# A change to a kernel

A Trainium2 kernel in raw Bass for eight cores. Each change is traced through the code before it is run; then its result is given, and at the end why.

## The inputs

From the reference program:

~~~python
D_MODEL = 2048
BATCH = 4
SEQ = 4096
DEPTH = 1
HEAD_DIM = 64
ATTN_WIDTH = D_MODEL // 2
CONV_WIDTH_CH = D_MODEL - ATTN_WIDTH
N_Q_HEADS = ATTN_WIDTH // HEAD_DIM
N_KV_HEADS = 4
GROUP = N_Q_HEADS // N_KV_HEADS
KV_WIDTH = N_KV_HEADS * HEAD_DIM
N_CONV_GROUPS = CONV_WIDTH_CH // HEAD_DIM
CONV_WIDTH = 3
WINDOW = 128
ROT_DIM = HEAD_DIM // 4
ROPE_THETA = 500000.0
D_FF = ((8 * D_MODEL // 3 + 255) // 256) * 256
IN_WIDTH = ATTN_WIDTH + 2 * KV_WIDTH + 3 * CONV_WIDTH_CH
SPLITS = [ATTN_WIDTH,
          ATTN_WIDTH + KV_WIDTH,
          ATTN_WIDTH + 2 * KV_WIDTH,
          ATTN_WIDTH + 2 * KV_WIDTH + CONV_WIDTH_CH,
          ATTN_WIDTH + 2 * KV_WIDTH + 2 * CONV_WIDTH_CH]
ATTN_SCALE = HEAD_DIM ** -0.5
DEEPNORM_ALPHA = (2 * DEPTH) ** 0.25
DEEPNORM_BETA = (8 * DEPTH) ** -0.25
LN_EPS = 1e-5
RMS_EPS = 1e-6
kernel_name = "hymba_conv_swa_sink_deepnorm_layer"
def setup_inputs(seed: int = 0) -> dict:
    key = jax.random.key(seed)
    ks = jax.random.split(key, 16)
    f32 = jnp.float32
    x = jax.random.normal(ks[0], (BATCH, SEQ, D_MODEL), f32)
    offset = jax.random.randint(ks[1], (BATCH, 1), 0, 1024, dtype=jnp.int32)
    positions = (offset + jnp.arange(SEQ, dtype=jnp.int32)[None, :]).astype(jnp.int32)
    w_in = jax.random.normal(ks[2], (DEPTH, D_MODEL, IN_WIDTH), f32) * D_MODEL ** -0.5
    conv_w = jax.random.normal(ks[3], (DEPTH, CONV_WIDTH, CONV_WIDTH_CH), f32) * CONV_WIDTH ** -0.5
    sinks = jax.random.normal(ks[4], (DEPTH, N_Q_HEADS), f32) * 0.5
    g_attn = 1.0 + 0.02 * jax.random.normal(ks[5], (DEPTH, ATTN_WIDTH), f32)
    g_conv = 1.0 + 0.02 * jax.random.normal(ks[6], (DEPTH, CONV_WIDTH_CH), f32)
    w_out = jax.random.normal(ks[7], (DEPTH, D_MODEL, D_MODEL), f32) * (DEEPNORM_BETA * D_MODEL ** -0.5)
    ln1_g = 1.0 + 0.02 * jax.random.normal(ks[8], (DEPTH, D_MODEL), f32)
    ln1_b = 0.02 * jax.random.normal(ks[9], (DEPTH, D_MODEL), f32)
    w_gate = jax.random.normal(ks[10], (DEPTH, D_MODEL, D_FF), f32) * D_MODEL ** -0.5
    w_up = jax.random.normal(ks[11], (DEPTH, D_MODEL, D_FF), f32) * D_MODEL ** -0.5
    w_down = jax.random.normal(ks[12], (DEPTH, D_FF, D_MODEL), f32) * (DEEPNORM_BETA * D_FF ** -0.5)
    ln2_g = 1.0 + 0.02 * jax.random.normal(ks[13], (DEPTH, D_MODEL), f32)
    ln2_b = 0.02 * jax.random.normal(ks[14], (DEPTH, D_MODEL), f32)
    return {"x": x, "positions": positions, "w_in": w_in, "conv_w": conv_w,
            "sinks": sinks, "g_attn": g_attn, "g_conv": g_conv, "w_out": w_out,
            "ln1_g": ln1_g, "ln1_b": ln1_b, "w_gate": w_gate, "w_up": w_up,
            "w_down": w_down, "ln2_g": ln2_g, "ln2_b": ln2_b}
~~~

## The kernel

This version passes the check below. Parts that the changes do not touch are left out, as marked.

~~~python
import numpy as np
import ml_dtypes
import concourse.bass as bass
import concourse.mybir as mybir
from concourse.bass_utils import run_bass_kernel_spmd
F32 = mybir.dt.float32
BF16 = mybir.dt.bfloat16
I32 = mybir.dt.int32
U8 = mybir.dt.uint8
ALU = mybir.AluOpType
AF = mybir.ActivationFunctionType
AX = mybir.AxisListType
D = 2048
DFF = 5632
NTILE = 17
TOK = NTILE * 128
ALPHA = 2.0 ** 0.25
ATTN_SCALE = 0.125
LN_EPS = 1e-5
RMS_EPS = 1e-6
TWO_PI = 6.283185307179586
C1 = 6.28125
C2 = float(np.float32(TWO_PI - C1))
C3 = float(np.float32(TWO_PI - C1 - C2))
NWS = 3
GRAN = 256
def _dsize(dt):
    return {F32: 4, BF16: 2, I32: 4, U8: 1}[dt]
class Op:
    __slots__ = ("eng", "fn", "r", "w", "dma", "inc", "seq")
    def __init__(self, eng, fn, r, w, dma):
        self.eng, self.fn, self.r, self.w, self.dma = eng, fn, r, w, dma
        self.inc = False
        self.seq = 0
class Prog:
    def __init__(self, nc):
        self.nc = nc
        self.ops = []
        self.E = {"pe": nc.tensor, "act": nc.scalar, "dve": nc.vector, "pool": nc.gpsimd, "sp": nc.sync}
    def add(self, eng, fn, r=(), w=(), dma=None):
        rk, wk = {}, {}
        for x in r:
            for k in (x.res if isinstance(x, View) else (x,)):
                rk[k] = True
                if isinstance(k, tuple) and k[0] == "ps":
                    wk[k] = True
        for x in w:
            for k in (x.res if isinstance(x, View) else (x,)):
                wk[k] = True
        self.ops.append(Op(eng, fn, tuple(rk), tuple(wk), dma))
    def emit(self, final_wait_eng="sp"):
# ... lines 52 to 100 left out
        def sem_of(op):
            key = ("dma", op.dma) if op.dma is not None else op.eng
            if key not in sems:
                sems[key] = nc.alloc_semaphore(f"s{len(sems)}")
            return sems[key]
# ... lines 106 to 126 left out
        for key, v in cnt.items():
            if isinstance(key, tuple) and key[0] == "dma":
                fe.wait_ge(sems[key], v)
        self.stats = dict(n_ops=n, n_wait=nwait, n_sems=len(sems))
class View:
    __slots__ = ("ap", "res")
    def __init__(self, ap, res):
        self.ap, self.res = ap, res
def build():
    nc = bass.Bass("TRN2", target_bir_lowering=False)
    pr = Prog(nc)
    def din(name, shape, dt):
        return nc.dram_tensor(name, list(shape), dt, kind="ExternalInput")
# ... lines 140 to 142 left out
    w_qkv = din("w_qkv", [3, 128, 8192], F32)
    w_cbu = din("w_cbu", [8, 128, 6144], F32)
    w_out = din("w_out", [4, 128, 8192], F32)
# ... lines 146 to 148 left out
    gattn_d = din("gattn", [1, 1024], F32)
    ln1g_d = din("ln1g", [1, D], F32)
    ln1b_d = din("ln1b", [1, D], F32)
# ... lines 152 to 155 left out
    out_c = nc.dram_tensor("out_c", [2048, D], F32, kind="ExternalOutput")
    h1_d = nc.dram_tensor("h1_scr", [2048, D], F32, kind="Internal")
    h1T_d = nc.dram_tensor("h1T_scr", [4, 128, 8192], BF16, kind="Internal")
    total = int(nc.sbuf_bytes_remaining) - 64
    slab = nc.alloc_sbuf_tensor("slab", [128, total], U8)
    base = int(nc.lookup_mloc(slab).addr)
    addr = {}
    class Region:
        def __init__(self, lo, hi):
            self.o, self.hi = lo, hi
        def sb(self, name, free, dt):
            al = GRAN if free * _dsize(dt) >= 1024 else 32
            self.o = (self.o + al - 1) // al * al
            h = nc.alloc_sbuf_tensor_at(name, [128, free], dt, offset=base + self.o)
            addr[id(h)] = (self.o, _dsize(dt))
            self.o += free * _dsize(dt)
            assert self.o <= self.hi, (name, self.o, self.hi)
            return h
    R = Region(0, total)
    ident = R.sb("ident", 128, BF16)
    small = R.sb("small", 224, F32)
    wsl = [R.sb(f"w{i}", 8192, BF16) for i in range(NWS)]
    body = R.o
    A = Region(body, total)
    KT = A.sb("KT", 2 * TOK, BF16)
    Vt = A.sb("Vt", NTILE * 260, BF16)
    xT = A.sb("xT", 4 * 2048, BF16)
    a_first = A.o
    qtok = [A.sb(f"qtok{i}", 1024, BF16) for i in range(4)]
    ktok = [A.sb(f"ktok{i}", 256, BF16) for i in range(4)]
    ropeA = [A.sb(f"ropeA{i}", 128, F32) for i in range(2)]
    ropeB = [A.sb(f"ropeB{i}", 128, F32) for i in range(2)]
    qT = A.sb("qT", 8 * 512, BF16)
    mT = A.sb("mT", 16 * 512, BF16)
    gattn = A.sb("gattn", 1024, F32)
    ones = A.sb("ones", 128, BF16)
    masks = A.sb("masks", 512, BF16)
    cf = A.sb("cf", 64, F32)
    expsink = A.sb("expsink", 16, F32)
    cosT = A.sb("cosT", NTILE * 8, F32)
    snT = A.sb("snT", NTILE * 16, F32)
    zh = A.sb("zh", 16, F32)
    xhz = A.sb("xhz", 32, BF16)
    xpA = A.sb("xpA", 2048, F32)
    junk = A.sb("junk", 512, BF16)
    lngb = A.sb("lngb", 2 * 2048, F32)
    xpQ = Region(addr[id(qtok[0])][0], total).sb("xpQ", 2048, F32)
    assert addr[id(qtok[3])][0] == addr[id(qtok[0])][0] + 3 * 2048
    xpT = Region(addr[id(qT)][0], total).sb("xpT", 2048, F32)
    s_lo = A.o
    rows = [A.sb(f"rows{i}", 2048, F32) for i in range(4)]
    h1b = [A.sb(f"h1b{i}", 2048, BF16) for i in range(2)]
    h1Ts = A.sb("h1Ts", 16 * 512, BF16)
    s_hi = A.o
    S = Region(s_lo, s_hi)
    usb = [S.sb(f"usb{i}", 512, F32) for i in range(2)]
    zc = [S.sb(f"zc{i}", 514, F32) for i in range(2)]
    ybuf = [S.sb(f"y{i}", 512, F32) for i in range(2)]
    sq = [S.sb(f"sq{i}", 512, BF16) for i in range(2)]
    obuf = S.sb("obuf", 8 * 512, F32)
    rstd_c = S.sb("rstd_c", 512, F32)
    pT = [S.sb(f"pT{i}", 1024, BF16) for i in range(4)]
    atok = [S.sb(f"atok{i}", 1024, F32) for i in range(2)]
    mtok = [S.sb(f"mtok{i}", 1024, BF16) for i in range(2)]
    xTh = Region(s_hi - 4096 - 32, s_hi).sb("xTh", 2048, BF16)
    P0 = Region(s_lo, s_hi)
    posi = P0.sb("posi", NTILE, I32)
    posf = P0.sb("posf", NTILE, F32)
    NA = NTILE * 8
    alo, ang, kf, rr, rc, mm_ = [P0.sb(n, NA, F32) for n in ("alo", "ang", "kf", "rr", "rc", "mm_")]
    ki = P0.sb("ki", NA, I32)
    F = Region(body, total)
    h1T = F.sb("h1T", 2 * 8192, BF16)
    assert F.o <= a_first, (F.o, a_first)
    sg = F.sb("sg", 512, F32)
    actT = F.sb("actT", 22 * 1024, BF16)
    lngb2 = F.sb("lngb2", 2 * 2048, F32)
    rows2 = [F.sb(f"rowsf{i}", 2048, F32) for i in range(8)]
    ps = nc.alloc_psum_tensor("ps", [128, 8 * 512], F32)
    psb = ps.bitcast(BF16)
    psid = {id(ps): 4, id(psb): 2}
    cache = {}
    def V(t, off, dims, p0=0, npart=128):
        dims = [list(x) for x in dims]
        key = (id(t), off, tuple(map(tuple, dims)))
        res = cache.get(key)
        if res is None:
            starts = [off]
            for st, c in dims[:-1]:
                starts = [s + st * i for s in starts for i in range(c)]
            st, c = dims[-1]
            lo_, hi_ = min(0, st * (c - 1)), max(0, st * (c - 1))
            out = {}
            if id(t) in psid:
                z = psid[id(t)]
                for s in starts:
                    for b in range((s + lo_) * z // 2048, (s + hi_) * z // 2048 + 1):
                        out[("ps", b)] = True
            else:
                a0, z = addr[id(t)]
                for s in starts:
                    for g in range((a0 + (s + lo_) * z) // GRAN, (a0 + (s + hi_ + 1) * z - 1) // GRAN + 1):
                        out[g] = True
            res = cache[key] = tuple(out)
        Fr = t.shape[1]
        return View(bass.AP(t, p0 * Fr + off, [[Fr, npart]] + dims), res)
    def DAP(t, off, dims):
        return bass.AP(t, off, [list(x) for x in dims])
    def PS(b, off=0, n=512):
        return V(ps, b * 512 + off, [[1, n]])
    def sm(o, n=1):
        return V(small, o, [[1, n]])
    def mm(out, lhsT, rhs, start, stop):
        pr.add("pe", lambda e: e.matmul(out.ap, lhsT=lhsT.ap, rhs=rhs.ap, start=start, stop=stop), r=[lhsT, rhs], w=[out])
    def transpose(out, in_):
        idv = V(ident, 0, [[1, 128]])
        pr.add("pe", lambda e: e.transpose(out=out.ap, in_=in_.ap, identity=idv.ap), r=[in_, idv], w=[out])
    def act(out, in_, func, scale=1.0, bias=None, accum=None):
        kw = {}
        r, w = [in_], [out]
        if isinstance(scale, View):
            r.append(scale)
            kw["scale"] = scale.ap
        elif scale != 1.0:
            kw["scale"] = scale
        if bias is not None:
            r.append(bias)
            kw["bias"] = bias.ap
        if accum is not None:
            w.append(accum)
            kw["accum_out"] = accum.ap
        pr.add("act", lambda e: e.activation(out=out.ap, in_=in_.ap, func=func, **kw), r=r, w=w)
    def acopy(out, in_):
        pr.add("act", lambda e: e.copy(out=out.ap, in_=in_.ap), r=[in_], w=[out])
    def tt(out, in0, in1, op):
        pr.add("dve", lambda e: e.tensor_tensor(out=out.ap, in0=in0.ap, in1=in1.ap, op=op), r=[in0, in1], w=[out])
    def ts(out, in0, s1, s2, op0, op1=None):
        r = [in0] + [s for s in (s1, s2) if isinstance(s, View)]
        g = lambda s: s.ap if isinstance(s, View) else s
        if op1 is None:
            pr.add("dve", lambda e: e.tensor_scalar(out=out.ap, in0=in0.ap, scalar1=g(s1), scalar2=None, op0=op0), r=r, w=[out])
        else:
            pr.add("dve", lambda e: e.tensor_scalar(out=out.ap, in0=in0.ap, scalar1=g(s1), scalar2=g(s2), op0=op0, op1=op1), r=r, w=[out])
    def stt(out, in0, s, in1, op0, op1, accum=None):
        r = [in0, in1] + ([s] if isinstance(s, View) else [])
        w = [out] + ([accum] if accum is not None else [])
        sv = s.ap if isinstance(s, View) else s
        kw = {"accum_out": accum.ap} if accum is not None else {}
        pr.add("dve", lambda e: e.scalar_tensor_tensor(out=out.ap, in0=in0.ap, scalar=sv, in1=in1.ap, op0=op0, op1=op1, **kw), r=r, w=w)
    def dcopy(out, in_):
        pr.add("dve", lambda e: e.tensor_copy(out=out.ap, in_=in_.ap), r=[in_], w=[out])
    def memset(out, val):
        pr.add("dve", lambda e: e.memset(out.ap, val), w=[out])
    def load(eng, out, src, key, r=()):
        pr.add(eng, lambda e: e.dma_start(out=out.ap, in_=src), r=r, w=[out], dma=key)
    def store(dst, in_, key, w=()):
        pr.add("sp", lambda e: e.dma_start(out=dst, in_=in_.ap), r=[in_], w=w, dma=key)
    sm_next = [0]
    def smalloc(n=1):
        o = sm_next[0]
        sm_next[0] += n
        assert sm_next[0] <= 224
        return o
    ws_i = [0]
    def next_ws():
        s = ws_i[0] % NWS
        ws_i[0] += 1
        return s
    def wload(src, n):
        s = next_ws()
        load("pool", V(wsl[s], 0, [[1, n]]), src, ("w", s, 0))
        return s
    def wload2(src):
        s = next_ws()
        for h in range(2):
            load("pool", V(wsl[s], h * 4096, [[1, 4096]]), src[:, h * 4096:(h + 1) * 4096], ("w", s, h))
        return s
    def xload(tile):
        if tile == 0:
            load("pool", V(xTh, 0, [[1, 2048]]), xT_c[0, :, :], ("xTh",))
        else:
            i = (tile - 1) % 4
            load("pool", V(xT, i * 2048, [[1, 2048]]), xT_c[tile, :, :], ("xT", i))
    full = lambda t, n: V(t, 0, [[1, n]])
    load("sp", full(posi, NTILE), pos_c.ap(), ("c", "posi"))
    load("sp", full(cf, 64), cf_d.ap(), ("c", "cf"))
    load("sp", full(ident, 128), ident_d.ap(), ("c", "ident"))
    load("sp", full(masks, 512), mask_d.ap(), ("c", "masks"))
    s_kv = next_ws()
    xload(0)
    for i_ in range(4):
        load("pool", V(wsl[s_kv], i_ * 2048, [[1, 2048]]), w_qkv[2, :, i_ * 2048:(i_ + 1) * 2048], ("wkv", i_))
    for t_ in range(1, 5):
        xload(t_)
    memset(full(ones, 128), 1.0)
    memset(V(Vt, 64, [[65, NTILE * 4]]), 1.0)
    EPS_RMS, EPS_LN = sm(smalloc()), sm(smalloc())
    memset(EPS_RMS, RMS_EPS)
    memset(EPS_LN, LN_EPS)
    a1 = lambda t: full(t, NA)
    dcopy(full(posf, NTILE), full(posi, NTILE))
    bcp = V(posf, 0, [[1, NTILE], [0, 8]])
    tt(V(ang, 0, [[8, NTILE], [1, 8]]), bcp, V(cf, 0, [[0, NTILE], [1, 8]]), ALU.mult)
    tt(V(alo, 0, [[8, NTILE], [1, 8]]), bcp, V(cf, 8, [[0, NTILE], [1, 8]]), ALU.mult)
    ts(a1(kf), a1(ang), 1.0 / TWO_PI, None, ALU.mult)
    dcopy(a1(ki), a1(kf))
    dcopy(a1(kf), a1(ki))
    stt(a1(rr), a1(kf), -C1, a1(ang), ALU.mult, ALU.add)
    stt(a1(rr), a1(kf), -C2, a1(rr), ALU.mult, ALU.add)
    stt(a1(rr), a1(kf), -C3, a1(rr), ALU.mult, ALU.add)
    tt(a1(rr), a1(rr), a1(alo), ALU.add)
    def wrap(t):
        ts(a1(mm_), a1(t), float(np.pi), -TWO_PI, ALU.is_gt, ALU.mult)
        tt(a1(t), a1(t), a1(mm_), ALU.add)
        ts(a1(mm_), a1(t), -float(np.pi), TWO_PI, ALU.is_lt, ALU.mult)
        tt(a1(t), a1(t), a1(mm_), ALU.add)
        ts(a1(t), a1(t), 3.1415925, -3.1415925, ALU.min, ALU.max)
# ... lines 373 to 379 left out
    act(full(expsink, 16), V(cf, 48, [[1, 16]]), AF.Exp)
    def ln_stats(o):
        def s1():
            pr.add("dve", lambda e: e.tensor_reduce(out=V(small, o + 8, [[1, 2]]).ap, in_=V(small, o, [[4, 2], [1, 4]]).ap, op=ALU.add, axis=AX.X), r=[sm(o, 8)], w=[sm(o + 8, 2)])
            ts(sm(o + 10), sm(o + 8), -1.0 / D, None, ALU.mult)
            tt(sm(o + 11), sm(o + 10), sm(o + 10), ALU.mult)
            stt(sm(o + 11), sm(o + 9), 1.0 / D, sm(o + 11), ALU.mult, ALU.subtract)
            act(sm(o + 12), sm(o + 11), AF.Ln, bias=EPS_LN)
            act(sm(o + 13), sm(o + 12), AF.Exp, scale=-0.5)
        return s1
    def ln_apply(row, o, gb, half=None):
        lo, n = (0, 2048) if half is None else (half * 1024, 1024)
        def s2():
            rv = V(row, lo, [[1, n]])
            stt(rv, rv, sm(o + 10), V(gb, lo, [[1, n]]), ALU.add, ALU.mult)
            stt(rv, rv, sm(o + 13), V(gb, 2048 + lo, [[1, n]]), ALU.mult, ALU.add)
        return s2
    ln1_o = [smalloc(14) for _ in range(4)]
    att_o = smalloc(2 * 8 + 4 * 3)
    def ln1_tail(p, t, banks):
        hb = h1b[t % 2]
        def cast():
            store(h1_d[(4 * p + t) * 128:(4 * p + t + 1) * 128, :], full(rows[t], 2048), ("h1", t), w=[("dh1", 4 * p + t)])
            acopy(full(hb, 2048), full(rows[t], 2048))
        def tr():
            b0, b1 = (nb8(), nb8()) if p == 3 else banks
            for c in range(16):
                b = b0 if c < 8 else b1
                transpose(V(psb, b * 1024 + (c % 8) * 128, [[1, 128]]), V(hb, c * 128, [[1, 128]]))
            acopy(V(h1Ts, t * 128, [[512, 8], [1, 128]]), V(psb, b0 * 1024, [[128, 8], [1, 128]]))
            dcopy(V(h1Ts, 8 * 512 + t * 128, [[512, 8], [1, 128]]), V(psb, b1 * 1024, [[128, 8], [1, 128]]))
            if t == 3:
                store(h1T_d[p, :, :], full(h1Ts, 8192), ("h1Ts",), w=[("dh1T", p)])
        return cast, tr
    bank = [0]
    def nb8():
        b = bank[0] % 8
        bank[0] += 1
        return b
    def h1T_load(b_):
        for th in range(2):
            load("sp", V(h1T, th * 8192, [[1, 8192]]), h1T_d[2 * b_ + th, :, :], ("h1T", th), r=[("dh1T", 2 * b_ + th)])
    bg = {}
    def run_bg(point):
        for f in bg.pop(point, ()):
            f()
    wq = {}
    wq[2] = s_kv
    for p in range(4):
        tiles = ([0] if p == 0 else []) + [1 + 4 * p + i for i in range(4)]
        rot = [4, 5, 6, 7]
        ri = [0]
        def nb():
            b = rot[ri[0] % 4]
            ri[0] += 1
            return b
        def xcol(tile, c):
            if tile == 0:
                return V(xTh, c * 128, [[1, 128]])
            return V(xT, ((tile - 1) % 4) * 2048 + c * 128, [[1, 128]])
        def rope(b, tile, nh, dst, dst_dims, i):
            if nh == 8:
                hd = [[64, 8]]
                bc = lambda t_, o_, inner: V(t_, o_, [[0, 8]] + inner)
                tmp = lambda t_: V(t_, 0, [[16, 8], [1, 16]])
                tmp3 = lambda t_: V(t_, 0, [[16, 8], [8, 2], [1, 8]])
            else:
                hd = [[64, 4]]
                bc = lambda t_, o_, inner: V(t_, o_, [[0, 4]] + inner)
                tmp = lambda t_: V(t_, 0, [[16, 4], [1, 16]])
                tmp3 = lambda t_: V(t_, 0, [[16, 4], [8, 2], [1, 8]])
            tt(tmp3(ropeA[i]), V(ps, b * 512, hd + [[8, 2], [1, 8]]), bc(cosT, tile * 8, [[0, 2], [1, 8]]), ALU.mult)
            tt(tmp3(ropeB[i]), V(ps, b * 512 + 8, hd + [[-8, 2], [1, 8]]), bc(snT, tile * 16, [[8, 2], [1, 8]]), ALU.mult)
            tt(V(dst[0], dst[1], dst_dims), tmp(ropeA[i]) if nh == 8 else V(ropeA[i], 0, [[32, 2], [16, 2], [1, 16]]),
               tmp(ropeB[i]) if nh == 8 else V(ropeB[i], 0, [[32, 2], [16, 2], [1, 16]]), ALU.add)
        def qkv_group(cg, tile):
            s = wq[cg]
            b = nb()
            for c in range(16):
                mm(PS(b), xcol(tile, c), V(wsl[s], c * 512, [[1, 512]]), c == 0, c == 15)
            i = (tile + cg) % 2
            tl = (tile - 1) % 4
            if cg < 2:
                q = qtok[tl]
                acopy(V(q, cg * 64 + 16, [[128, 8], [1, 48]]), V(ps, b * 512 + 16, [[64, 8], [1, 48]]))
                rope(b, tile, 8, (q, cg * 64), [[128, 8], [1, 16]], i)
            else:
                kt = ktok[tl]
                acopy(V(kt, 16, [[64, 2], [128, 2], [1, 48]]), V(ps, b * 512 + 16, [[128, 2], [64, 2], [1, 48]]))
                acopy(V(Vt, tile * 260, [[65, 4], [1, 64]]), V(ps, b * 512 + 256, [[64, 4], [1, 64]]))
                rope(b, tile, 4, (kt, 0), [[64, 2], [128, 2], [1, 16]], i)
        def k_tr(tile):
            tl = (tile - 1) % 4
            b = nb()
            for c in range(2):
                transpose(V(psb, b * 1024 + c * 128, [[1, 128]]), V(ktok[tl], c * 128, [[1, 128]]))
            dcopy(V(KT, tile * 128, [[TOK, 2], [1, 128]]), V(psb, b * 1024, [[128, 2], [1, 128]]))
        def q_tr(tile):
            tl = (tile - 1) % 4
            b = nb()
            for j in range(8):
                transpose(V(psb, b * 1024 + j * 128, [[1, 128]]), V(qtok[tl], j * 128, [[1, 128]]))
            acopy(V(qT, tl * 128, [[512, 8], [1, 128]]), V(psb, b * 1024, [[128, 8], [1, 128]]))
        def att_scores(a):
            t, c = a // 2, a % 2
            gp = 4 * p + t
            mko = 256 if (p == 0 and t == 0) else 0
            for ci, tile in ((0, gp), (1, gp + 1)):
                for kk in range(2):
                    mm(PS(2 * kk + ci), V(KT, c * TOK + tile * 128, [[1, 128]], p0=64 * kk, npart=64),
                       V(qT, 4 * c * 512 + t * 128, [[512, 4], [1, 128]], p0=64 * kk, npart=64), True, True)
            for kk in range(2):
                buf = pT[(2 * a + kk) % 4]
                act(full(buf, 1024), V(ps, 2 * kk * 512, [[1, 1024]]), AF.Exp, scale=ATTN_SCALE)
                pr_v = V(buf, 0, [[512, 2], [128, 4], [1, 128]])
                tt(pr_v, pr_v, V(masks, mko, [[128, 2], [0, 4], [1, 128]]), ALU.mult)
        def att_pv(a):
            t, c = a // 2, a % 2
            gp = 4 * p + t
            for kk in range(2):
                kv = c + 2 * kk
                buf = pT[(2 * a + kk) % 4]
                for g in range(4):
                    for ci, tile in ((0, gp), (1, gp + 1)):
                        mm(PS(2 * kk, g * 65, 65), V(buf, ci * 512 + g * 128, [[1, 128]]), V(Vt, tile * 260 + kv * 65, [[1, 65]]), ci == 0, ci == 1)
            at = atok[t % 2]
            so = att_o + 16 + (t % 4) * 3
            for kk in range(2):
                kv = c + 2 * kk
                do = att_o + 8 * kk
                tt(sm(do, 4), V(ps, 2 * kk * 512 + 64, [[65, 4]]), V(expsink, 4 * kv, [[1, 4]]), ALU.add)
                pr.add("dve", lambda e, do=do: e.reciprocal(out=sm(do + 4, 4).ap, in_=sm(do, 4).ap), r=[sm(do, 4)], w=[sm(do + 4, 4)])
                tt(V(at, kv * 256, [[64, 4], [1, 64]]), V(ps, 2 * kk * 512, [[65, 4], [1, 64]]), V(small, do + 4, [[1, 4], [0, 64]]), ALU.mult)
            sqv = V(at, c * 256, [[512, 2], [1, 256]])
            act(V(junk, 0, [[256, 2], [1, 256]]), sqv, AF.Square, accum=sm(so + c))
        def att_norm(t):
            so = att_o + 16 + (t % 4) * 3
            tt(sm(so + 2), sm(so), sm(so + 1), ALU.add)
            act(sm(so + 2), sm(so + 2), AF.Ln, scale=1.0 / 1024.0, bias=EPS_RMS)
            act(sm(so + 2), sm(so + 2), AF.Exp, scale=-0.5)
            stt(full(mtok[t % 2], 1024), full(atok[t % 2], 1024), sm(so + 2), full(gattn, 1024), ALU.mult, ALU.mult)
        def att_mt(t):
            for j in range(8):
                transpose(V(psb, 3 * 1024 + j * 128, [[1, 128]]), V(mtok[t % 2], j * 128, [[1, 128]]))
            acopy(V(mT, t * 128, [[512, 8], [1, 128]]), V(psb, 3 * 1024, [[128, 8], [1, 128]]))
        def conv_mm(s, g, b):
            for c in range(16):
                mm(PS(b), V(wsl[s], c * 384 + g * 128, [[1, 128]]), V(xT, c * 128, [[2048, 4], [1, 128]]), c == 0, c == 15)
        def conv_halo(s):
            for g, off in ((0, 0), (2, 2)):
                for c in range(16):
                    mm(PS(1, off, 2), V(wsl[s], c * 384 + g * 128, [[1, 128]]), V(xhz, c * 2, [[1, 2]]), c == 0, c == 15)
        qn = [0]
        def q_step(cg, tile):
            qkv_group(cg, tile)
            run_bg(qn[0])
            qn[0] += 1
        if p == 0:
            dcopy(V(xhz, 0, [[2, 16], [1, 2]]), V(xTh, 126, [[128, 16], [1, 2]]))
            wq[0] = wload2(w_qkv[0, :, :])
            wq[1] = wload2(w_qkv[1, :, :])
        own = tiles[-4:]
        for i, tile in enumerate(tiles):
            q_step(2, tile)
            if i >= 2:
                k_tr(tiles[i - 2])
        cbu = {}
        cbu[0] = wload(w_cbu[0, :, :], 6144)
        q_step(0, own[0])
        k_tr(own[2])
        q_step(0, own[1])
        k_tr(own[3])
        for tile in own[2:]:
            q_step(0, tile)
        cbu[1] = wload(w_cbu[1, :, :], 6144)
        q_step(1, own[0])
        q_step(1, own[1])
        q_tr(own[0])
        q_step(1, own[2])
        att_scores(0)
        q_tr(own[1])
        q_step(1, own[3])
        cbu[2] = wload(w_cbu[2, :, :], 6144)
        att_pv(0)
        q_tr(own[2])
        if p == 0:
            load("sp", full(gattn, 1024), DAP(gattn_d, 0, [[0, 128], [1, 1024]]), ("c", "gattn"))
            load("sp", V(lngb, 0, [[1, 2048]]), DAP(ln1g_d, 0, [[0, 128], [1, D]]), ("lng", 0))
            load("sp", V(lngb, 2048, [[1, 2048]]), DAP(ln1b_d, 0, [[0, 128], [1, D]]), ("lng", 1))
        def xpl(dt):
            dst, key = ((xpA, 0), (xpQ, 1), (xpT, 2), (xpA, 0))[dt]
            r0 = (1 + 4 * p) * 128
            load("sp", V(dst, 0, [[512, 4], [1, 512]]), DAP(x_c, r0 * D + dt * 512, [[D, 128], [128 * D, 4], [1, 512]]), ("xp", key))
        xpl(0)
        wo = {}
        BS = 7
        for u in range(8):
            s = cbu[u]
            zs = u % 2
            a = u + 1
            if a < 8:
                att_scores(a)
            conv_mm(s, 0, 4)
            if u == 0:
                q_tr_late = own[3]
                b_save = rot
                tl = (q_tr_late - 1) % 4
                for j in range(8):
                    transpose(V(psb, 7 * 1024 + j * 128, [[1, 128]]), V(qtok[tl], j * 128, [[1, 128]]))
                acopy(V(qT, tl * 128, [[512, 8], [1, 128]]), V(psb, 7 * 1024, [[128, 8], [1, 128]]))
            conv_mm(s, 2, 5)
            if p == 0:
                conv_halo(s)
            acopy(full(usb[zs], 512), PS(5))
            if p == 0:
                o_uh = att_o
                uh = V(rstd_c, 2 * u, [[1, 2]])
                acopy(uh, PS(1, 2, 2))
                tt(V(zc[zs], 0, [[1, 2]]), PS(1, 0, 2), uh, ALU.mult)
            else:
                dcopy(V(zc[zs], 0, [[1, 2]]), V(zh, 2 * u, [[1, 2]]))
            if u == 1:
                xpl(1)
            elif u == 7:
                xpl(2)
            if a < 8:
                att_pv(a)
            if u in (1, 3, 5, 7):
                att_mt(u // 2)
            if u >= 1:
                mm(PS(BS), full(ones, 128), full(sq[(u - 1) % 2], 512), u == 1, False)
            tt(V(zc[zs], 2, [[1, 512]]), PS(4), full(usb[zs], 512), ALU.mult)
            act(full(ybuf[zs], 512), V(zc[zs], 2, [[1, 512]]), AF.Copy, scale=V(cf, 16 + 3 * u + 2, [[1, 1]]))
            dcopy(V(zh, 2 * u, [[1, 2]]), V(zc[zs], 512, [[1, 2]]))
            stt(full(ybuf[zs], 512), V(zc[zs], 1, [[1, 512]]), V(cf, 16 + 3 * u + 1, [[1, 1]]), full(ybuf[zs], 512), ALU.mult, ALU.add)
            stt(full(ybuf[zs], 512), V(zc[zs], 0, [[1, 512]]), V(cf, 16 + 3 * u, [[1, 1]]), full(ybuf[zs], 512), ALU.mult, ALU.add)
            if a < 8 and a % 2 == 1:
                att_norm(a // 2)
            conv_mm(s, 1, 6)
            if u + 3 < 8:
                cbu[u + 3] = wload(w_cbu[u + 3, :, :], 6144)
            elif u + 3 - 8 < 3:
                d_ = u + 3 - 8
                wo[d_] = wload2(w_out[d_, :, :])
            ob = V(obuf, u * 512, [[1, 512]])
            tt(ob, PS(6), full(ybuf[zs], 512), ALU.mult)
            act(full(sq[zs], 512), ob, AF.Square)
        if p < 3:
            for i in range(4):
                xload(1 + 4 * (p + 1) + i)
        else:
            h1T_load(0)
        def og(dt, t, b, lo):
            for c in range(8 * lo, 8 * lo + 8):
                mm(PS(b), V(mT, c * 512 + t * 128, [[1, 128]]), V(wsl[wo[dt]], c * 512, [[1, 512]]), c == 0, c == 15)
        order = [(dt, t) for dt in range(4) for t in range(4)]
        lead = {}
        for k in range(5):
            lead[k] = k
            og(order[k][0], order[k][1], k, 0)
            if k == 0:
                mm(PS(BS), full(ones, 128), full(sq[1], 512), False, True)
        act(full(rstd_c, 512), PS(BS), AF.Ln, scale=1.0 / 1024.0, bias=EPS_RMS)
        act(full(rstd_c, 512), full(rstd_c, 512), AF.Exp, scale=-0.5)
        for j in range(8):
            stt(V(mT, (8 + j) * 512, [[1, 512]]), V(obuf, j * 512, [[1, 512]]), V(cf, 40 + j, [[1, 1]]), full(rstd_c, 512), ALU.mult, ALU.mult)
        def o_evac(k, b):
            dt, t = order[k]
            o = ln1_o[t]
            rv = V(rows[t], dt * 512, [[1, 512]])
            stt(rv, V((xpA, xpQ, xpT, xpA)[dt], t * 512, [[1, 512]]), ALPHA, PS(b), ALU.mult, ALU.add, accum=sm(o + dt))
            act(full(junk, 512), rv, AF.Square, accum=sm(o + 4 + dt))
        bseq = [5, 6, 7, 0, 1, 2, 3, 4]
        for k, (dt, t) in enumerate(order):
            if k < 5:
                b = k
            else:
                b = bseq[(k - 5) % 8]
                og(dt, t, b, 0)
            og(dt, t, b, 1)
            if k == 3:
                wo[3] = wload2(w_out[3, :, :])
            elif k in (7, 11, 15) and p < 3:
                cg = {7: 2, 11: 0, 15: 1}[k]
                wq[cg] = wload2(w_qkv[cg, :, :])
            o_evac(k, b)
            if k == 3:
                xpl(3)
            if k >= 13:
                ln_stats(ln1_o[k - 13])()
        ln_stats(ln1_o[3])()
        bg = {}
        for t in range(4):
            cast, tr = ln1_tail(p, t, ((0, 1), (2, 3))[t % 2])
            bg.setdefault(2 * t, []).append(ln_apply(rows[t], ln1_o[t], lngb, 0))
            bg.setdefault(2 * t + 1, []).extend([ln_apply(rows[t], ln1_o[t], lngb, 1), cast])
            bg.setdefault(2 * t + 3, []).append(tr)
    ln2_o = [smalloc(14) for _ in range(8)]
    load_seq = []
    for b_ in range(2):
        for hf in range(2):
            load_seq += [("gu", hf * 11 + i) for i in range(11)]
            load_seq += [("dn", hf * 2 + pc, dt) for dt in range(3 if b_ + hf == 2 else 4) for pc in range(2)]
    lpos = [0]
    slot_of = {}
    def ensure(n):
        while lpos[0] < min(n, len(load_seq)):
            k = load_seq[lpos[0]]
            if k[0] == "gu":
                slot_of[lpos[0]] = wload(w_gu[k[1], :, :], 8192)
            else:
                slot_of[lpos[0]] = wload(w_down[k[1], k[2], :, :], 5632)
            lpos[0] += 1
    use = [0]
    def take():
        i = use[0]
        use[0] += 1
        ensure(i + NWS)
        return slot_of[i]
    todo = []
    gn = [0]
    def ln2_full(b_, t):
        def f1():
            ln_stats(ln2_o[t])()
            ln_apply(rows2[t], ln2_o[t], lngb2)()
            r0 = (8 * b_ + t) * 128
            store(out_c[r0:r0 + 128, :], full(rows2[t], 2048), ("out", t))
        return f1
    def rows_load(b_, t):
        r0 = (8 * b_ + t) * 128
        load("sp", full(rows2[t], 2048), h1_d[r0:r0 + 128, :], ("rows2", t), r=[("dh1", 8 * b_ + t)])
    for b_ in range(2):
        for hf in range(2):
            for fp in range(11):
                s = take()
                for i in range(2):
                    f = 2 * fp + i
                    for th in range(2):
                        bg_, bu_ = nb8(), nb8()
                        for gi, bb in ((0, bg_), (1, bu_)):
                            for c in range(16):
                                mm(PS(bb), V(wsl[s], c * 512 + gi * 256 + i * 128, [[1, 128]]), V(h1T, th * 8192 + c * 512, [[1, 512]]), c == 0, c == 15)
                        act(full(sg, 512), PS(bg_), AF.Silu)
                        tt(V(actT, f * 1024 + th * 512, [[1, 512]]), PS(bu_), full(sg, 512), ALU.mult)
                        if b_ == 0 and hf == 0:
                            run_bg(gn[0])
                        gn[0] += 1
                    if b_ == 0 and hf == 0 and f == 4:
                        load("sp", V(lngb2, 0, [[1, 2048]]), DAP(ln2g_d, 0, [[0, 128], [1, D]]), ("lng2", 0))
                        load("sp", V(lngb2, 2048, [[1, 2048]]), DAP(ln2b_d, 0, [[0, 128], [1, D]]), ("lng2", 1))
                        for t in range(8):
                            rows_load(0, t)
                    if b_ == 1 and hf == 0 and f >= 1 and todo:
                        t = todo.pop(0)
                        ln2_full(0, t)()
                        if t >= 2:
                            rows_load(1, t - 2)
                        if t == 7:
                            rows_load(1, 6)
                            rows_load(1, 7)
            if hf == 1 and b_ == 0:
                h1T_load(1)
            final = b_ == 1 and hf == 1
            def dn(b, w, w0, pc, t):
                for k in range(11):
                    mm(PS(b), V(actT, (pc * 11 + k) * 1024 + t * 128, [[1, 128]]), V(w, w0 + k * 512, [[1, 512]]), pc == 0 and k == 0, pc == 1 and k == 10)
            def d_evac(b, dt, t):
                rv = V(rows2[t], dt * 512, [[1, 512]])
                if hf == 0:
                    stt(rv, rv, ALPHA, PS(b), ALU.mult, ALU.add)
                else:
                    stt(rv, rv, 1.0, PS(b), ALU.mult, ALU.add, accum=sm(ln2_o[t] + dt))
                    act(full(sg, 512), rv, AF.Square, accum=sm(ln2_o[t] + 4 + dt))
            for dt in range(2 if final else 4):
                bks = [nb8() for _ in range(8)]
                for pc in range(2):
                    s = take()
                    for t in range(8):
                        dn(bks[t], wsl[s], 0, pc, t)
                        if pc == 1:
                            d_evac(bks[t], dt, t)
                if final and dt == 0:
                    for pc in range(2):
                        load("pool", V(h1T, pc * 8192, [[1, 5632]]), w_down[2 + pc, 3, :, :], ("wl", pc))
            if final:
                s0, s1 = take(), take()
                for t in range(8):
                    for dt, ws_ in ((2, ((wsl[s0], 0), (wsl[s1], 0))), (3, ((h1T, 0), (h1T, 8192)))):
                        b = nb8()
                        for pc in range(2):
                            dn(b, ws_[pc][0], ws_[pc][1], pc, t)
                        d_evac(b, dt, t)
                    ln2_full(1, t)()
            if hf == 1 and b_ == 0:
                todo = list(range(8))
    pr.emit()
    return nc, pr
def _host_consts():
    bf = ml_dtypes.bfloat16
    ident = np.eye(128, dtype=np.float32).astype(bf)
    k = np.arange(128)[:, None]
    q = np.arange(128)[None, :]
    maskp = (k > q).astype(np.float32).astype(bf)
    maskc = (k <= q).astype(np.float32).astype(bf)
    inv64 = 500000.0 ** (-np.arange(0, 16, 2, dtype=np.float64) / 16.0)
    hi = inv64.astype(np.float32)
    lo = (inv64 - hi.astype(np.float64)).astype(np.float32)
    invf = np.broadcast_to(np.concatenate([hi, lo])[None, :], (128, 16)).copy()
    return ident, maskp, maskc, invf
_CACHE = {}
def make_in_maps(x, positions, w_in, conv_w, sinks, g_attn, g_conv, w_out, ln1_g, ln1_b, w_gate, w_up, w_down, ln2_g, ln2_b, cores=range(8)):
    ident, maskp, maskc, invf = _host_consts()
    f = lambda a: np.ascontiguousarray(np.asarray(a, dtype=np.float32))
# ... lines 793 to 795 left out
    qkv = f(wi[:, :1536].reshape(16, 128, 3, 512).transpose(2, 1, 0, 3)).reshape(3, 128, 8192)
    cbu = f(wi[:, 1536:].reshape(16, 128, 3, 8, 128).transpose(3, 1, 0, 2, 4)).reshape(8, 128, 6144)
    wo = f(np.asarray(w_out[0]).reshape(16, 128, 4, 512).transpose(2, 1, 0, 3)).reshape(4, 128, 8192)
# ... lines 799 to 828 left out
def kernel(**inputs):
    if "nc" not in _CACHE:
        _CACHE["nc"] = build()[0]
    nc = _CACHE["nc"]
    maps = make_in_maps(**inputs)
    res = run_bass_kernel_spmd(nc, maps, core_ids=list(range(8)))
    out = np.empty((4, 4096, D), np.float32)
    for core in range(8):
        b, half = core // 2, core % 2
        out[b, half * 2048:(half + 1) * 2048] = np.asarray(res.results[core]["out_c"])
    return out
~~~

## The check

Each version is built for the chip and then run in the instruction-level simulator with its race detector on. The run must end, and the outputs must be finite and agree with the reference within bounds. A version can fail by a data race, a semaphore race, a deadlock, NaN or inf, wrong values, a read of memory that it has not written, or a refusal by the build. The simulator fills memory that was never written with NaN and refuses most reads of bytes that still belong to an earlier tile.

## Change 1, to the kernel above

~~~diff
--- before.py
+++ after.py
@@ -177,48 +177,56 @@
     wsl = [R.sb(f"w{i}", 8192, BF16) for i in range(NWS)]
     body = R.o
     A = Region(body, total)
-    KT = A.sb("KT", 2 * TOK, BF16)
-    Vt = A.sb("Vt", NTILE * 260, BF16)
+    KT = A.sb("KT", 2 * 640, BF16)
+    Vt = A.sb("Vt", 5 * 260, BF16)
     xT = A.sb("xT", 4 * 2048, BF16)
-    a_first = A.o
-    qtok = [A.sb(f"qtok{i}", 1024, BF16) for i in range(4)]
     ktok = [A.sb(f"ktok{i}", 256, BF16) for i in range(4)]
+    rope_lo = (A.o + GRAN - 1) // GRAN * GRAN
+    A.o = rope_lo
     ropeA = [A.sb(f"ropeA{i}", 128, F32) for i in range(2)]
     ropeB = [A.sb(f"ropeB{i}", 128, F32) for i in range(2)]
-    qT = A.sb("qT", 8 * 512, BF16)
-    mT = A.sb("mT", 16 * 512, BF16)
     gattn = A.sb("gattn", 1024, F32)
-    ones = A.sb("ones", 128, BF16)
     masks = A.sb("masks", 512, BF16)
-    cf = A.sb("cf", 64, F32)
-    expsink = A.sb("expsink", 16, F32)
     cosT = A.sb("cosT", NTILE * 8, F32)
     snT = A.sb("snT", NTILE * 16, F32)
     zh = A.sb("zh", 16, F32)
     xhz = A.sb("xhz", 32, BF16)
-    xpA = A.sb("xpA", 2048, F32)
+    expsink = A.sb("expsink", 16, F32)
+    A.o = max(A.o, body + 4 * 8192)
+    wsl.append(A.sb("w3", 8192, BF16))
+    qtok = [A.sb(f"qtok{i}", 1024, BF16) for i in range(4)]
+    qT = A.sb("qT", 8 * 512, BF16)
+    mT = A.sb("mT", 16 * 512, BF16)
+    ones = A.sb("ones", 128, BF16)
+    cf = A.sb("cf", 64, F32)
     junk = A.sb("junk", 512, BF16)
     lngb = A.sb("lngb", 2 * 2048, F32)
-    xpQ = Region(addr[id(qtok[0])][0], total).sb("xpQ", 2048, F32)
+    xpA = A.sb("xpA", 2048, F32)
+    at_ = lambda t: Region(addr[id(t)][0], total)
+    xpQ = at_(qtok[0]).sb("xpQ", 2048, F32)
     assert addr[id(qtok[3])][0] == addr[id(qtok[0])][0] + 3 * 2048
-    xpT = Region(addr[id(qT)][0], total).sb("xpT", 2048, F32)
+    xpT = at_(qT).sb("xpT", 2048, F32)
+    h1Ts = at_(mT).sb("h1Ts", 16 * 512, BF16)
     s_lo = A.o
     rows = [A.sb(f"rows{i}", 2048, F32) for i in range(4)]
+    b_lo = A.o
     h1b = [A.sb(f"h1b{i}", 2048, BF16) for i in range(2)]
-    h1Ts = A.sb("h1Ts", 16 * 512, BF16)
-    s_hi = A.o
-    S = Region(s_lo, s_hi)
+    xpB = at_(h1b[0]).sb("xpB", 2048, F32)
+    S = Region(s_lo, b_lo)
+    atok = [S.sb(f"atok{i}", 1024, F32) for i in range(2)]
+    pT = [S.sb(f"pT{i}", 1024, BF16) for i in range(4)]
+    mtok = [S.sb(f"mtok{i}", 1024, BF16) for i in range(2)]
+    zc = [S.sb(f"zc{i}", 514, F32) for i in range(2)]
+    sq = [S.sb(f"sq{i}", 512, BF16) for i in range(2)]
+    rstd_c = S.sb("rstd_c", 512, F32)
+    obuf = [S.sb("ob0", 512, F32), Region(rope_lo, rope_lo + 2048).sb("ob1", 512, F32)]
+    S = Region(b_lo, total)
     usb = [S.sb(f"usb{i}", 512, F32) for i in range(2)]
-    zc = [S.sb(f"zc{i}", 514, F32) for i in range(2)]
     ybuf = [S.sb(f"y{i}", 512, F32) for i in range(2)]
-    sq = [S.sb(f"sq{i}", 512, BF16) for i in range(2)]
-    obuf = S.sb("obuf", 8 * 512, F32)
-    rstd_c = S.sb("rstd_c", 512, F32)
-    pT = [S.sb(f"pT{i}", 1024, BF16) for i in range(4)]
-    atok = [S.sb(f"atok{i}", 1024, F32) for i in range(2)]
-    mtok = [S.sb(f"mtok{i}", 1024, BF16) for i in range(2)]
-    xTh = Region(s_hi - 4096 - 32, s_hi).sb("xTh", 2048, BF16)
-    P0 = Region(s_lo, s_hi)
+    obuf += [S.sb(f"ob{i}", 512, F32) for i in range(2, 8)]
+    s_hi = S.o
+    xTh = Region(s_hi - 4096, s_hi).sb("xTh", 2048, BF16)
+    P0 = Region(s_lo, b_lo)
     posi = P0.sb("posi", NTILE, I32)
     posf = P0.sb("posf", NTILE, F32)
     NA = NTILE * 8
@@ -226,7 +234,7 @@
     ki = P0.sb("ki", NA, I32)
     F = Region(body, total)
     h1T = F.sb("h1T", 2 * 8192, BF16)
-    assert F.o <= a_first, (F.o, a_first)
+    assert F.o <= addr[id(wsl[3])][0]
     sg = F.sb("sg", 512, F32)
     actT = F.sb("actT", 22 * 1024, BF16)
     lngb2 = F.sb("lngb2", 2 * 2048, F32)
@@ -316,19 +324,30 @@
         sm_next[0] += n
         assert sm_next[0] <= 224
         return o
+    ab_seq = [(w_, i) for p in range(4) for w_, n in (("qkv", 3), ("cbu", 8), ("out", 4)) for i in ((2, 0, 1) if w_ == "qkv" else range(n))]
+    ab_n = [0, 0]
+    def ab_load():
+        i = ab_n[0]
+        ab_n[0] += 1
+        if i >= len(ab_seq):
+            return
+        w_, k = ab_seq[i]
+        src = {"qkv": w_qkv, "cbu": w_cbu, "out": w_out}[w_][k, :, :]
+        n = 6144 if w_ == "cbu" else 8192
+        s = i % 4
+        parts = 4 if i == 0 else (1 if w_ == "cbu" else 2)
+        for h in range(parts):
+            m = n // parts
+            load("pool", V(wsl[s], h * m, [[1, m]]), src[:, h * m:(h + 1) * m], ("w", s, h))
+    def ab_take():
+        i = ab_n[1]
+        ab_n[1] += 1
+        return i % 4
     ws_i = [0]
-    def next_ws():
+    def wload(src, n):
         s = ws_i[0] % NWS
         ws_i[0] += 1
-        return s
-    def wload(src, n):
-        s = next_ws()
         load("pool", V(wsl[s], 0, [[1, n]]), src, ("w", s, 0))
-        return s
-    def wload2(src):
-        s = next_ws()
-        for h in range(2):
-            load("pool", V(wsl[s], h * 4096, [[1, 4096]]), src[:, h * 4096:(h + 1) * 4096], ("w", s, h))
         return s
     def xload(tile):
         if tile == 0:
@@ -341,14 +360,14 @@
     load("sp", full(cf, 64), cf_d.ap(), ("c", "cf"))
     load("sp", full(ident, 128), ident_d.ap(), ("c", "ident"))
     load("sp", full(masks, 512), mask_d.ap(), ("c", "masks"))
-    s_kv = next_ws()
     xload(0)
-    for i_ in range(4):
-        load("pool", V(wsl[s_kv], i_ * 2048, [[1, 2048]]), w_qkv[2, :, i_ * 2048:(i_ + 1) * 2048], ("wkv", i_))
+    ab_load()
     for t_ in range(1, 5):
         xload(t_)
+    for _ in range(3):
+        ab_load()
     memset(full(ones, 128), 1.0)
-    memset(V(Vt, 64, [[65, NTILE * 4]]), 1.0)
+    memset(V(Vt, 64, [[65, 20]]), 1.0)
     EPS_RMS, EPS_LN = sm(smalloc()), sm(smalloc())
     memset(EPS_RMS, RMS_EPS)
     memset(EPS_LN, LN_EPS)
@@ -424,7 +443,6 @@
         for f in bg.pop(point, ()):
             f()
     wq = {}
-    wq[2] = s_kv
     for p in range(4):
         tiles = ([0] if p == 0 else []) + [1 + 4 * p + i for i in range(4)]
         rot = [4, 5, 6, 7]
@@ -466,14 +484,14 @@
             else:
                 kt = ktok[tl]
                 acopy(V(kt, 16, [[64, 2], [128, 2], [1, 48]]), V(ps, b * 512 + 16, [[128, 2], [64, 2], [1, 48]]))
-                acopy(V(Vt, tile * 260, [[65, 4], [1, 64]]), V(ps, b * 512 + 256, [[64, 4], [1, 64]]))
+                acopy(V(Vt, tile % 5 * 260, [[65, 4], [1, 64]]), V(ps, b * 512 + 256, [[64, 4], [1, 64]]))
                 rope(b, tile, 4, (kt, 0), [[64, 2], [128, 2], [1, 16]], i)
         def k_tr(tile):
             tl = (tile - 1) % 4
             b = nb()
             for c in range(2):
                 transpose(V(psb, b * 1024 + c * 128, [[1, 128]]), V(ktok[tl], c * 128, [[1, 128]]))
-            dcopy(V(KT, tile * 128, [[TOK, 2], [1, 128]]), V(psb, b * 1024, [[128, 2], [1, 128]]))
+            dcopy(V(KT, tile % 5 * 128, [[640, 2], [1, 128]]), V(psb, b * 1024, [[128, 2], [1, 128]]))
         def q_tr(tile):
             tl = (tile - 1) % 4
             b = nb()
@@ -486,7 +504,7 @@
             mko = 256 if (p == 0 and t == 0) else 0
             for ci, tile in ((0, gp), (1, gp + 1)):
                 for kk in range(2):
-                    mm(PS(2 * kk + ci), V(KT, c * TOK + tile * 128, [[1, 128]], p0=64 * kk, npart=64),
+                    mm(PS(2 * kk + ci), V(KT, c * 640 + tile % 5 * 128, [[1, 128]], p0=64 * kk, npart=64),
                        V(qT, 4 * c * 512 + t * 128, [[512, 4], [1, 128]], p0=64 * kk, npart=64), True, True)
             for kk in range(2):
                 buf = pT[(2 * a + kk) % 4]
@@ -501,7 +519,7 @@
                 buf = pT[(2 * a + kk) % 4]
                 for g in range(4):
                     for ci, tile in ((0, gp), (1, gp + 1)):
-                        mm(PS(2 * kk, g * 65, 65), V(buf, ci * 512 + g * 128, [[1, 128]]), V(Vt, tile * 260 + kv * 65, [[1, 65]]), ci == 0, ci == 1)
+                        mm(PS(2 * kk, g * 65, 65), V(buf, ci * 512 + g * 128, [[1, 128]]), V(Vt, tile % 5 * 260 + kv * 65, [[1, 65]]), ci == 0, ci == 1)
             at = atok[t % 2]
             so = att_o + 16 + (t % 4) * 3
             for kk in range(2):
@@ -536,22 +554,22 @@
             qn[0] += 1
         if p == 0:
             dcopy(V(xhz, 0, [[2, 16], [1, 2]]), V(xTh, 126, [[128, 16], [1, 2]]))
-            wq[0] = wload2(w_qkv[0, :, :])
-            wq[1] = wload2(w_qkv[1, :, :])
         own = tiles[-4:]
+        wq[2] = ab_take()
         for i, tile in enumerate(tiles):
             q_step(2, tile)
             if i >= 2:
                 k_tr(tiles[i - 2])
-        cbu = {}
-        cbu[0] = wload(w_cbu[0, :, :], 6144)
+        ab_load()
+        wq[0] = ab_take()
         q_step(0, own[0])
         k_tr(own[2])
         q_step(0, own[1])
         k_tr(own[3])
         for tile in own[2:]:
             q_step(0, tile)
-        cbu[1] = wload(w_cbu[1, :, :], 6144)
+        ab_load()
+        wq[1] = ab_take()
         q_step(1, own[0])
         q_step(1, own[1])
         q_tr(own[0])
@@ -559,28 +577,28 @@
         att_scores(0)
         q_tr(own[1])
         q_step(1, own[3])
-        cbu[2] = wload(w_cbu[2, :, :], 6144)
+        ab_load()
         att_pv(0)
         q_tr(own[2])
         if p == 0:
-            load("sp", full(gattn, 1024), DAP(gattn_d, 0, [[0, 128], [1, 1024]]), ("c", "gattn"))
-            load("sp", V(lngb, 0, [[1, 2048]]), DAP(ln1g_d, 0, [[0, 128], [1, D]]), ("lng", 0))
-            load("sp", V(lngb, 2048, [[1, 2048]]), DAP(ln1b_d, 0, [[0, 128], [1, D]]), ("lng", 1))
+            behind = [V(wsl[wq[1]], 4096, [[1, 4096]])]
+            load("sp", full(gattn, 1024), DAP(gattn_d, 0, [[0, 128], [1, 1024]]), ("c", "gattn"), r=behind)
         def xpl(dt):
-            dst, key = ((xpA, 0), (xpQ, 1), (xpT, 2), (xpA, 0))[dt]
+            dst, key = ((xpA, 0), (xpQ, 1), (xpT, 2), (xpB, 3))[dt]
             r0 = (1 + 4 * p) * 128
             load("sp", V(dst, 0, [[512, 4], [1, 512]]), DAP(x_c, r0 * D + dt * 512, [[D, 128], [128 * D, 4], [1, 512]]), ("xp", key))
-        xpl(0)
-        wo = {}
+        if p > 0:
+            xpl(0)
         BS = 7
         for u in range(8):
-            s = cbu[u]
+            s = ab_take()
             zs = u % 2
             a = u + 1
-            if a < 8:
+            if 0 < u < 7:
                 att_scores(a)
             conv_mm(s, 0, 4)
             if u == 0:
+                att_scores(a)
                 q_tr_late = own[3]
                 b_save = rot
                 tl = (q_tr_late - 1) % 4
@@ -600,6 +618,10 @@
                 dcopy(V(zc[zs], 0, [[1, 2]]), V(zh, 2 * u, [[1, 2]]))
             if u == 1:
                 xpl(1)
+            elif u == 3 and p == 0:
+                load("sp", V(lngb, 0, [[1, 2048]]), DAP(ln1g_d, 0, [[0, 128], [1, D]]), ("lng", 0))
+                load("sp", V(lngb, 2048, [[1, 2048]]), DAP(ln1b_d, 0, [[0, 128], [1, D]]), ("lng", 1))
+                xpl(0)
             elif u == 7:
                 xpl(2)
             if a < 8:
@@ -616,12 +638,8 @@
             if a < 8 and a % 2 == 1:
                 att_norm(a // 2)
             conv_mm(s, 1, 6)
-            if u + 3 < 8:
-                cbu[u + 3] = wload(w_cbu[u + 3, :, :], 6144)
-            elif u + 3 - 8 < 3:
-                d_ = u + 3 - 8
-                wo[d_] = wload2(w_out[d_, :, :])
-            ob = V(obuf, u * 512, [[1, 512]])
+            ab_load()
+            ob = full(obuf[u], 512)
             tt(ob, PS(6), full(ybuf[zs], 512), ALU.mult)
             act(full(sq[zs], 512), ob, AF.Square)
         if p < 3:
@@ -629,6 +647,8 @@
                 xload(1 + 4 * (p + 1) + i)
         else:
             h1T_load(0)
+        xpl(3)
+        wo = [ab_take() for _ in range(4)]
         def og(dt, t, b, lo):
             for c in range(8 * lo, 8 * lo + 8):
                 mm(PS(b), V(mT, c * 512 + t * 128, [[1, 128]]), V(wsl[wo[dt]], c * 512, [[1, 512]]), c == 0, c == 15)
@@ -642,12 +662,12 @@
         act(full(rstd_c, 512), PS(BS), AF.Ln, scale=1.0 / 1024.0, bias=EPS_RMS)
         act(full(rstd_c, 512), full(rstd_c, 512), AF.Exp, scale=-0.5)
         for j in range(8):
-            stt(V(mT, (8 + j) * 512, [[1, 512]]), V(obuf, j * 512, [[1, 512]]), V(cf, 40 + j, [[1, 1]]), full(rstd_c, 512), ALU.mult, ALU.mult)
+            stt(V(mT, (8 + j) * 512, [[1, 512]]), full(obuf[j], 512), V(cf, 40 + j, [[1, 1]]), full(rstd_c, 512), ALU.mult, ALU.mult)
         def o_evac(k, b):
             dt, t = order[k]
             o = ln1_o[t]
             rv = V(rows[t], dt * 512, [[1, 512]])
-            stt(rv, V((xpA, xpQ, xpT, xpA)[dt], t * 512, [[1, 512]]), ALPHA, PS(b), ALU.mult, ALU.add, accum=sm(o + dt))
+            stt(rv, V((xpA, xpQ, xpT, xpB)[dt], t * 512, [[1, 512]]), ALPHA, PS(b), ALU.mult, ALU.add, accum=sm(o + dt))
             act(full(junk, 512), rv, AF.Square, accum=sm(o + 4 + dt))
         bseq = [5, 6, 7, 0, 1, 2, 3, 4]
         for k, (dt, t) in enumerate(order):
@@ -657,14 +677,9 @@
                 b = bseq[(k - 5) % 8]
                 og(dt, t, b, 0)
             og(dt, t, b, 1)
-            if k == 3:
-                wo[3] = wload2(w_out[3, :, :])
-            elif k in (7, 11, 15) and p < 3:
-                cg = {7: 2, 11: 0, 15: 1}[k]
-                wq[cg] = wload2(w_qkv[cg, :, :])
+            if t == 3:
+                ab_load()
             o_evac(k, b)
-            if k == 3:
-                xpl(3)
             if k >= 13:
                 ln_stats(ln1_o[k - 13])()
         ln_stats(ln1_o[3])()
@@ -673,7 +688,7 @@
             cast, tr = ln1_tail(p, t, ((0, 1), (2, 3))[t % 2])
             bg.setdefault(2 * t, []).append(ln_apply(rows[t], ln1_o[t], lngb, 0))
             bg.setdefault(2 * t + 1, []).extend([ln_apply(rows[t], ln1_o[t], lngb, 1), cast])
-            bg.setdefault(2 * t + 3, []).append(tr)
+            bg.setdefault(2 * t + 4, []).append(tr)
     ln2_o = [smalloc(14) for _ in range(8)]
     load_seq = []
     for b_ in range(2):
@@ -698,6 +713,9 @@
         return slot_of[i]
     todo = []
     gn = [0]
+    def ln2_half(t, h):
+        ln_apply(rows2[t], ln2_o[t], lngb2, h)()
+        store(out_c[(8 + t) * 128:(9 + t) * 128, h * 1024:(h + 1) * 1024], V(rows2[t], h * 1024, [[1, 1024]]), ("outh", t, h))
     def ln2_full(b_, t):
         def f1():
             ln_stats(ln2_o[t])()
@@ -769,7 +787,13 @@
                         for pc in range(2):
                             dn(b, ws_[pc][0], ws_[pc][1], pc, t)
                         d_evac(b, dt, t)
-                    ln2_full(1, t)()
+                        if dt == 2 and t > 0:
+                            ln_stats(ln2_o[t - 1])()
+                            ln2_half(t - 1, 0)
+                            ln2_half(t - 1, 1)
+                ln_stats(ln2_o[7])()
+                ln2_half(7, 0)
+                ln2_half(7, 1)
             if hf == 1 and b_ == 0:
                 todo = list(range(8))
     pr.emit()
~~~

### Trace

1. Hunks in order.
 - Layout: KT and Vt shrink to five tile slots. A fourth weight slot `w3` is added. `h1Ts` is placed on mT and `xpB` on h1b. `obuf` becomes eight buffers, with ob1 on ropeA/ropeB. usb and ybuf sit over h1b.
 - The h1T assert now compares with w3.
 - `ab_seq`/`ab_load`/`ab_take` replace the phase-A loads. The start-up loads and the Vt ones memset change.
 - KT and Vt indices become `tile % 5`.
 - The lngb loads and, in pass 0, xpl(0) move; the gattn load gains `r=behind`. Scores at u=0 move behind the first conv group.
 - xpl(3) moves ahead of the output projection and uses xpB.
 - The transpose callback moves from `2 * t + 3` to `2 * t + 4`.
 - The last LN2 is split into halves.

2. Byte map, needed for all overlays. ident takes 256 and small 896, giving 1152. The slots start at 1280 and take 3*16384, so body is 50432, which is 197*256. Offsets below are relative to body.
 - KT 0..2560, Vt ..5160, xT 5376..21760, ktok ..23808, rope_lo 23808, ropes ..25856.
 - gattn ..29952, masks ..30976, cosT ..31520, snT 31744..32832, zh, xhz and expsink to 33024.
 - w3 33024..49408, qtok ..57600, qT ..65792, mT/h1Ts 65792..82176, ones ..82432, cf ..82688, junk ..83712, lngb ..100096, xpA ..108288.
 - rows 108288..141056, h1b[0] 141056..145152, h1b[1] 145152..149248, ob2..ob7 to 161536.
 - F region: h1T 0..32768, sg ..34816, actT ..79872, lngb2 ..96256, rows2[i] at 96256+8192i, end 161792.

3. Does it fit? The old A region also ended at 161536 by the same sums, and F keeps its sizes and its end at 161792. The maximum is unchanged, so it closes. The S part below b_lo is 8192+8192+4096, then zc to 24840, sq 25088..27136, rstd_c ..29184 and ob0 ..31232, below 32768.

4. Weight ring. Sequence items 0..3 load at start: qkv2, qkv0, qkv1, cbu0. `ab_load` after the K/V steps loads item 4 into slot 0, once item 0 was last used. At u the loop takes item 3+u and then loads item 7+u into the same slot after `conv_mm(s, 1, 6)`. The four w_out items are taken together, and the load at `t == 3` follows each dt's last matmul. Per pass there are 3+8+4 = 15 loads and 15 takes, so it remains aligned. It closes.

5. KT/Vt ring. Pass p=1 writes tiles 5..8 into slots 0,1,2,3. Attention for gp=4 reads tile 4, slot 4, which is kept. In p=3, tiles 13..16 use slots 3,4,0,1, and tile 12 is in slot 2. The ones memset covers 20 = 5*4 columns, and the V copy writes only 64 of each 65. It closes.

6. xp overlays. xpQ lands on qtok at u=1, after the late transposes at u=0. xpT lands on qT at u=7, after `att_scores(7)` at u=6. xpB fills 141056..149248, exactly usb and ybuf, after their last reads in the u loop. These are correct in program order.

7. Scores at u=0: `att_scores(1)` is issued after `conv_mm(s, 0, 4)` and before `att_pv(1)`. For u=1..6 nothing moves, and u=7 has no score. It closes.

8. Is ob1 intact until it is read? It occupies 23808..25856. The ropes are idle during the u loop. In p=3, however, after the loop comes `h1T_load(0)`, whose th=1 half writes 16384..32768. Only later does `stt(V(mT, (8 + j) * 512, [[1, 512]]), full(obuf[j], 512), ...` read j=1. Both share granules, so the read is ordered after the load and receives bf16 h1T bits viewed as fp32. One of sixteen contraction chunks is wrong for the 512 tokens of pass 3. This is a certain value fault. The new assert compares F.o only with w3 and does not catch it.

9. Transpose callbacks in passes 1..3. They run at steps 4, 6, 8, 10 of 0..11. h1b[0] is cast at 1, transposed at 4 and recast at 5. h1b[1] is cast at 3, transposed at 6, recast at 7 and transposed at 10. `att_scores(0)` comes after step 10, and mT is first written at u=1. It closes.

10. The p=3 callbacks run in the feed-forward, `if b_ == 0 and hf == 0: run_bg(gn[0])`. Each f has two gn values, so f=4 covers gn 8 and 9. Right after, `f == 4` loads lngb2 and `for t in range(8): rows_load(0, t)`. The old point for t=3 was gn 9, before these loads. The new point is gn 10, in f=5, after them. Is anything of tr(3) beneath those loads?
 - tr(3) reads h1b[1], 145152..149248. rows2[5] is 137216..145408 and rows2[6] is 145408..153600. Together they cover all of h1b[1], so the bf16 tile cast at gn 7 is lost.
 - tr(3) also writes h1Ts columns up to 82176, while lngb2 starts at 79872, so the start of the LN2 gain is damaged too.

11. What does tr(3) read? It reads fp32 rows of h1 viewed as bf16. Every second element is the low half of an fp32 mantissa, with nearly arbitrary bits. About one in 256 of those has exponent 0xFF, which is NaN or inf. The tile holds 128*2048 elements, half of them low halves, so hundreds are non-finite. They pass through the transpose into h1Ts, then `store(h1T_d[p, :, :], ...)` with p=3, then `h1T_load(1)` and the gate and up matmuls of b_=1. Token tile 15 becomes NaN through Silu, w_down and LN2.

12. Is this a race? View granules for h1b[1] and rows2 coincide, so the dependency lists order the load before the transpose. emit is partly left out, but the recorded order itself is the wrong one, so waits do not repair it.

13. LN2 split. At dt=2 of tile t, `ln_stats(ln2_o[t - 1])` follows both evacuations of tile t-1, and tile 7 is handled after the loop. The halves cover 0..2047. It closes.

14. Weighing. Two certain faults exist. Step 8 gives finite wrong values in pass 3. Steps 10 and 11 give non-finite numbers in h1T for the last tile, reaching out_c. A finiteness check or a NaN stop meets the second before any comparison of values. No printed line points to a build refusal, race or deadlock. The forecast is NaN or inf, with wrong values as the runner-up.

Verdict before the run: it produces NaN or inf (chance of passing: 2 in 100).

### Result

The version read memory that it had not written, or went out of bounds.

~~~text
RuntimeError: Attempt to read data for sbuf tensor ob1_102 (id: 66) accessed memory that's potentially conflicting with
  - h1T_123 (line 169, 
~~~

## Trying a fix

Step 8 found it: the refused reader is ob1_102, the conflicting tensor h1T_123; the message is cut after line 169. `h1T_load(0)` must follow the `stt` that reads `obuf[j]`. The same slip, steps 10 and 11: the `f == 4` loads precede tr(3), so they move to f=5.

~~~diff
--- before.py
+++ after.py
@@ -646,6 +646,4 @@
             for i in range(4):
                 xload(1 + 4 * (p + 1) + i)
-        else:
-            h1T_load(0)
         xpl(3)
         wo = [ab_take() for _ in range(4)]
@@ -664,4 +662,6 @@
         for j in range(8):
             stt(V(mT, (8 + j) * 512, [[1, 512]]), full(obuf[j], 512), V(cf, 40 + j, [[1, 1]]), full(rstd_c, 512), ALU.mult, ALU.mult)
+        if p == 3:
+            h1T_load(0)
         def o_evac(k, b):
             dt, t = order[k]
@@ -743,5 +743,5 @@
                             run_bg(gn[0])
                         gn[0] += 1
-                    if b_ == 0 and hf == 0 and f == 4:
+                    if b_ == 0 and hf == 0 and f == 5:
                         load("sp", V(lngb2, 0, [[1, 2048]]), DAP(ln2g_d, 0, [[0, 128], [1, D]]), ("lng2", 0))
                         load("sp", V(lngb2, 2048, [[1, 2048]]), DAP(ln2b_d, 0, [[0, 128], [1, D]]), ("lng2", 1))
~~~

After the `stt` loop nothing of pass 3 reads bytes 0..32768 of the body, so h1T may land there. At f=5 the callback of gn 10 has already run, so h1b[1] and h1Ts are dead before rows2 and lngb2 are loaded, long before their first use. Sizes, semaphore keys and load counts stay the same. The remaining risk is a third overlay fault that the first stop hid; the byte map shows none. Chance of passing: 88 in 100.

The patched version passed the check.

The run confirms that both moves together pass, with the fourth slot, the five-tile rings and the overlays kept; neither hunk was tested alone, and the patched version was not run on a chip. The patch cures the fault. It gives up issuing `h1T_load(0)` ahead of the first output-projection matmuls, and the `lngb2` and `rows2` loads move one `f` later. For the second, restoring `2 * t + 3` in pass 3 alone was another place (not run).

## Why change 1 failed

The check refuses most reads of bytes that a later write has claimed for another tensor, the `stt` read of ob1 among them. The granules that `add` records make the two accesses dependent in program order (most of `emit`, which turns them into waits, is left out), so waits cannot help when that order puts the overwriting load first.

Before the change `assert F.o <= a_first` held h1T to KT, Vt and xT, and obuf lay in the S region. The new assert compares only with `w3` and permits the overlap.

The second fault follows the same rule from the code, though no run showed it alone: tr(3) must be recorded before the loads that cover h1b[1] and the end of h1Ts. The old point `2 * t + 3` put it at gn 9, the last callback before the `f == 4` loads.

A chip would be harmed by the first fault: the recorded order puts the load before the read, so one of the sixteen contraction chunks for the 512 tokens of pass 3 would be built from h1T bits (not run).

The trace in hindsight. The forecast was not right: it named NaN or inf, and the run stopped at a refused read. Step 8 nevertheless found the exact cause, and its byte ranges recount correctly.

Step 14 is false in its forecast: it weighs a NaN stop only against a comparison of values and leaves out the refusal of a read of reclaimed bytes. The ob1 read in pass 3 comes before the feed-forward, and the check refuses such a read itself.

The second fault, of steps 10 and 11, was never reached by a run, but it recounts from the code. The patched version does not have it, since `f == 5` places the loads after gn 11, past the callback of gn 10. The result leaves the NaN estimate of step 11 open.

To carry over. When a layout change puts a live buffer under a region that a later phase loads early, compare that load's byte range with every read and write of the old buffers still to come, and treat a loosened layout assert as a prompt for this. Do the same when a change moves such a read or write later, past a load. Where the checker refuses reads of reclaimed bytes, forecast the refusal at the first such read and not its numeric effect.
